# A change to a kernel

A Trainium2 kernel in raw Bass. Each change is traced through the code before it is run; then its result is given, and at the end why.

## The inputs

From the reference program:

~~~python
D_MODEL = 1024
BATCH = 1
SEQ = 256
DEPTH = 2
DEC_BATCH = 8
DEC_SEQ = 4
PAST_LEN = 1024
PAGE_SIZE = 128
C_CONV = 512
CONV_W = 31
N_HEADS = 8
N_KV = 2
HG = N_HEADS // N_KV
HEAD_DIM = 64
CMP_LEN = 32
CMP_STRIDE = 16
CMP_HID = 64
SLC_BLK = 64
N_SEL = 16
WINDOW = 512
ROPE_THETA = 10000.0
WIN_QBLK = 128
SLC_QBLK = 64
D_FF = ((-(-8 * D_MODEL // 3) + 255) // 256) * 256
ALPHA = (2.0 * DEPTH) ** 0.25
BETA = (8.0 * DEPTH) ** -0.25
LN_EPS = 1e-5
MASK_VALUE = -1e30
FORCE_SCORE = 1e4
KV_W = N_KV * HEAD_DIM
SPLIT_SIZES = (C_CONV, C_CONV, N_HEADS * HEAD_DIM, KV_W, KV_W, KV_W, KV_W, KV_W, KV_W, 3 * N_HEADS, D_MODEL, D_MODEL)
D_IN = sum(SPLIT_SIZES)
SCALE = HEAD_DIM ** -0.5
kernel_name = 'hybrid_conformer_nsa_decode_step'
~~~

The reference program's inputs, by name, type and shape:

~~~text
x_prompt: float32 [1, 256, 1024]
x_sample: float32 [8, 4, 1024]
cache_cmp_k: float32 [2, 80, 128, 2, 64]
cache_cmp_v: float32 [2, 80, 128, 2, 64]
cache_slc_k: float32 [2, 80, 128, 2, 64]
cache_slc_v: float32 [2, 80, 128, 2, 64]
state_win_k: float32 [2, 8, 512, 2, 64]
state_win_v: float32 [2, 8, 512, 2, 64]
state_conv: float32 [2, 8, 30, 512]
page_table: int32 [8, 8]
w_in: float32 [2, 1024, 4376]
cmp_pe_k: float32 [2, 32, 64]
cmp_w1_k: float32 [2, 32, 64, 64]
cmp_w2_k: float32 [2, 64, 64]
cmp_pe_v: float32 [2, 32, 64]
cmp_w1_v: float32 [2, 32, 64, 64]
cmp_w2_v: float32 [2, 64, 64]
conv_w: float32 [2, 31, 512]
conv_b: float32 [2, 512]
conv_ln_g: float32 [2, 512]
conv_ln_b: float32 [2, 512]
w_conv_out: float32 [2, 512, 1024]
w_attn_out: float32 [2, 512, 1024]
w_o: float32 [2, 1024, 1024]
ln1_g: float32 [2, 1024]
ln1_b: float32 [2, 1024]
w_gate: float32 [2, 1024, 2816]
w_up: float32 [2, 1024, 2816]
w_down: float32 [2, 2816, 1024]
ln2_g: float32 [2, 1024]
ln2_b: float32 [2, 1024]
~~~

## The kernel

This version passes the check below. Parts that the changes do not touch are left out, as marked.

~~~python
from contextlib import ExitStack
import numpy as np
import concourse.bass as bass
from concourse import mybir
F32 = mybir.dt.float32
F32R = mybir.dt.float32r
I32 = mybir.dt.int32
ALU = mybir.AluOpType
ACT = mybir.ActivationFunctionType
AX = mybir.AxisListType.X
P = 128
DEPTH, D_MODEL, SEQ, DEC_B, DEC_T = 2, 1024, 256, 8, 4
TOK = SEQ + DEC_B * DEC_T
TOKX = TOK + 2
# ... lines 15 to 26 left out
KD = D_MODEL // P
KC = C_CONV // P
KF = D_FF // P
NCMP_P = (SEQ - CMP_LEN) // STRIDE + 1
NCMP_S = (PAST + DEC_T - CMP_LEN) // STRIDE + 1
PAGES = PAST // PAGE
HALF = SEQ // P
TAIL = CONV_W - 1
CH_IN = 8 + 6 + 4 + 16
CH_MIX = KD
CH_WO = KD
# ... lines 38 to 40 left out
O_MIX = CH_IN
O_WO = O_MIX + 2 * KD
O_GU = O_WO + KD
O_DOWN = O_GU + 2 * KF
OUTS = O_DOWN + KD
SLOTS = 3
PAIRS = 3
AHEAD = SLOTS + PAIRS
EARLY = 18
FIRST_GU = CH_IN + CH_MIX + CH_WO
LEAD = EARLY + PAIRS
PG_SLOTS = 3
SMALL = {}
# ... lines 54 to 56 left out
    SMALL[_n] = slice(_at, _at + _w)
# ... lines 58 to 61 left out
for _n, _w in [("ident", P), ("turn", P), ("mean_c", P), ("group", P), ("cos", TOK), ("sin", TOK),
               ("causal", 2 * P), ("cmp_mask", HALF * 16), ("seen", HALF), ("new_mask", 2 * NEW), ("win_mask", 4),
               ("head", 8), ("spread", 2 * P), ("own_kv", 2), ("block", 14), ("masked", 14)]:
# ... lines 65 to 71 stand in the diff
def make_constants():
# ... lines 73 to 107 left out
def decoder_kernel(nc, xT, consts, page_table, weights, small, w1, w2, cmp_pages, slc_pages, win, past_u,
                   yT, kv_out, p_conv_out, s_conv_out, win_out):
    with ExitStack() as ctx:
        def tile(name, *free):
            return ctx.enter_context(nc.sbuf_tensor(name, [P] + list(free), F32))
        class Signal:
            def __init__(self, name, per_layer, unit=1, ahead=True):
                self.ahead = ahead
                self.sem, self.per_layer, self.unit, self.name = ctx.enter_context(nc.semaphore(name)), per_layer, unit, name
                self.count = 0
            def __call__(self, layer, k):
                assert (-self.per_layer if self.ahead else 0) < k <= self.per_layer, (self.name, k)
                return self.sem, layer * (self.per_layer * self.unit) + (self.per_layer * self.ahead + k) * self.unit
            def up(self, instruction):
                self.count += 1
                instruction.then_inc(self.sem, self.unit)
                return self.count
            def begin(self, eng):
                eng.sem_inc(self.sem, self.per_layer * self.unit)
            def end(self):
                assert self.count == self.per_layer, (self.name, self.count, self.per_layer)
        x_hi = ctx.enter_context(nc.sbuf_tensor("x_hi", [P, KD, TOKX], F32R))
        x_lo = ctx.enter_context(nc.sbuf_tensor("x_lo", [P, KD, TOKX], F32R))
# ... lines 131 to 140 left out
        resv = res[:, :].rearrange("p (k t) -> p k t", k=KD)
        sqv = sq[:, :].rearrange("p (k t) -> p k t", k=KD)
        u_p = tile("u_p", KC, TAIL + TOK)
# ... lines 144 to 149 left out
        nsa_hi = ctx.enter_context(nc.sbuf_tensor("nsa_hi", [P, KD, 24], F32R))
        nsa_lo = ctx.enter_context(nc.sbuf_tensor("nsa_lo", [P, KD, 24], F32R))
        conv_hi = nc.alloc_sbuf_tensor_at("conv_hi", [P, KC, TOK], F32R, offset=hid_at + 4 * 2 * KD * TOK)
        conv_lo = nc.alloc_sbuf_tensor_at("conv_lo", [P, KC, TOK], F32R, offset=nc.sbuf_base)
        u_s = tile("u_s", KC, DEC_B, TAIL + DEC_T)
# ... lines 155 to 160 stand in the diff
        k_raw = sq[:, 0:2 * TOK].rearrange("p (c t) -> p c t", c=2)
# ... lines 162 to 169 left out
        xc = sq[:, 576:1120].rearrange("p (a s n) -> p a s n", a=2, s=8)
# ... lines 171 to 179 left out
        rstd = sig_u[:, 1]
        sums = sig_u[:, 0]
        mean_sb = sqv[:, 1]
# ... lines 183 to 188 stand in the diff
        unit_top, unit_share, unit_total = tile("unit_top", 2, 8), tile("unit_share", 2, 8), tile("unit_total", 2, 8)
        imp = tile("imp", 2, 16)
# ... lines 191 to 196 stand in the diff
        w2_sb = tile("w2_sb", 2, 64)
        wch = tile("wch", SLOTS, 8, P)
        w_hi = ctx.enter_context(nc.sbuf_tensor("w_hi", [P, PAIRS, 8, P], F32R))
# ... lines 200 to 205 stand in the diff
        bank = [ctx.enter_context(nc.psum_tensor("proj%d" % i, [P, 512], F32)) for i in range(2)]
        ps_s = ctx.enter_context(nc.psum_tensor("ps_s", [P, 2, 512], F32))
        ps_w = ctx.enter_context(nc.psum_tensor("ps_w", [P, 512], F32))
        ps_t = ctx.enter_context(nc.psum_tensor("ps_t", [P, 2, 512], F32))
        ps_o = ctx.enter_context(nc.psum_tensor("ps_o", [P, 512], F32))
        ps_m = ps_t[:, 0, :]
# ... lines 212 to 215 left out
        seed_ps, mean_ps, square_ps = ps_o[:, 0:TOK], ps_s[:, 0, 0:TOK], ps_s[:, 1, 0:TOK]
# ... lines 217 to 228 stand in the diff
        pe_emb = [s(n).rearrange("p (c w) -> p c w", c=KD) for n in ("pek", "pev")]
# ... lines 230 to 237 left out
        kv_stored = Signal("kv_stored", 1, 16)
        conv_stored = Signal("conv_stored", 2, 16)
        win_stored = Signal("win_stored", 2, 16)
        out_done = Signal("out_done", OUTS)
# ... lines 242 to 259 left out
        out_read = [Signal("out_read%d" % i, OUTS // 2) for i in range(2)]
        ACT_ORDER, DVE_ORDER, POOL_ORDER = 256, 512, 64
        act_order = Signal("act_order", ACT_ORDER)
# ... lines 263 to 269 left out
        x_hi_ready = Signal("x_hi_ready", 3 * KD)
# ... lines 271 to 278 left out
        sd_ready = Signal("sd_ready", 3)
        swish_ready = Signal("swish_ready", 1)
        gexp1 = Signal("gexp1", 2)
        gwin_ready = Signal("gwin_ready", 2)
        gexp2 = Signal("gexp2", 2)
        gpt_act = Signal("gpt_act", 2)
        uexp = Signal("uexp", 8)
        upt_ready = Signal("upt_ready", 8)
        ax_ready = Signal("ax_ready", 4)
        x_ready = Signal("x_ready", 2 * KD)
        ffn_tanh = Signal("ffn_tanh", KF)
        dve_order = Signal("dve_order", DVE_ORDER)
# ... lines 291 to 301 left out
        normed = Signal("normed", 10)
        nsa_ready = Signal("nsa_ready", 1)
        x_lo_ready = Signal("x_lo_ready", 3 * KD)
# ... lines 305 to 314 left out
        spread_read = Signal("spread_read", 1)
        gneg1 = Signal("gneg1", 2)
        gimp = Signal("gimp", 2)
        gneg2 = Signal("gneg2", 2)
        gp_ready = Signal("gp_ready", 2)
        gpt_dve = Signal("gpt_dve", 2)
        gcopy_ready = Signal("gcopy_ready", 2)
        gm_read = Signal("gm_read", 2)
        go_ready = Signal("go_ready", 2)
        us_read = Signal("us_read", 8)
        uneg = Signal("uneg", 8)
        up_ready = Signal("up_ready", 8)
# ... lines 327 to 332 stand in the diff
        table_in = ctx.enter_context(nc.semaphore("table_in"))
        zeroed = ctx.enter_context(nc.semaphore("zeroed"))
        carrier_pe = ctx.enter_context(nc.semaphore("carrier_pe"))
        carrier_act = ctx.enter_context(nc.semaphore("carrier_act"))
        carrier_sp = ctx.enter_context(nc.semaphore("carrier_sp"))
        y_stored = ctx.enter_context(nc.semaphore("y_stored"))
# ... lines 339 to 379 left out
        block = ctx.enter_context(nc.Block())
        @block.sync
        def _(sp):
            for sig in chunk_in + [small_in, w1_in]:
                sig.begin(sp)
            def wait_alone(sem, value):
                sp.wait_ge(sem, value)
                sp.sem_inc(carrier_sp, 1)
# ... lines 388 to 419 left out
            def lead(layer, first):
                for j in range(LEAD):
                    load_chunk(layer, j)
                    if j == 0 and first:
# ... lines 424 to 431 stand in the diff
                    if j == SLOTS and first:
                        sp.wait_ge(table_in, 16)
# ... lines 434 to 474 left out
            body(DEPTH - 1, False)
# ... lines 476 to 482 stand in the diff
            sp.wait_ge(*conv_stored(DEPTH - 1, 2))
            sp.wait_ge(*win_stored(DEPTH - 1, 2))
        @block.gpsimd
        def _(pool):
# ... lines 487 to 508 left out
            lo_ready.count = 0
# ... lines 510 to 516 stand in the diff
                    return w.unsqueeze(2).unsqueeze(3).broadcast_to([P, KC, DEC_B, DEC_T])
                def do(i):
                    pool.wait_ge(*pool_order(layer, pool_order.up(i)))
# ... lines 520 to 523 left out
                        do(nc.gpsimd.tensor_tensor(out, out, tap_s[:], ALU.add))
                conv_s_ready.up(nc.gpsimd.tensor_tensor(out, out, tap_weight(s("conv_b")), ALU.add))
                def center_half():
                    pool.wait_ge(*mean_copied(layer, 2))
                    for c in range(SEED, KD, 2):
                        two = resv[:, c:c + 2]
                        half_centered.up(nc.gpsimd.tensor_tensor(two, two, mean_sb.unsqueeze(1).broadcast_to([P, 2, TOK]), ALU.subtract))
                for n in range(EARLY + PAIRS, CHUNKS):
# ... lines 532 to 541 left out
        def _(pe):
# ... lines 543 to 547 left out
            def start_out(layer, o):
# ... lines 549 to 572 stand in the diff
            def down(layer, n):
                ps = start_out(layer, O_DOWN + n)
# ... lines 575 to 620 left out
            def features_end(layer, which, step):
# ... lines 622 to 626 left out
                if step == 1:
                    pe.wait_ge(*squared(layer, 2 + 6 * which + 5))
                    mm(square_ps, k("mean_c"), sqv[:, KD - 2], start=False, stop=False)
                    pe.wait_ge(*block_shifted(layer, which, KD - 1))
                    stat_done.up(mm(mean_ps, k("mean_c"), resv[:, KD - 1], start=False, stop=True))
# ... lines 632 to 640 stand in the diff
                    pe.wait_ge(*xc_ready(layer, 1))
                    pe.wait_ge(*upt_ready(layer, 0))
# ... lines 643 to 782 left out
            def group_turn(layer, gr):
                pe.wait_ge(*gcopy_ready(layer, gr + 1))
# ... lines 785 to 795 stand in the diff
                    last = mm(dst, nsa_hi[:, kb], x_lo[:, kb, 0:TOK], start=False, stop=kb == KD - 1)
# ... lines 797 to 804 left out
                def turn(i):
                    o = (10, 12, 14, 15, 16, 17)[i]
# ... lines 807 to 812 stand in the diff
                    turned.up(mm(turn_ps[i][:, 0:TOK], k("turn"), src, start=True, stop=True))
# ... lines 814 to 900 left out
# ... lines 901 to 932 stand in the diff
                signal, count = last_use(user)
                act.wait_ge(*signal(layer, count - back * signal.per_layer))
                hi_ready.up(nc.scalar.activation(w_hi[:, n % PAIRS].rearrange("p k n -> p (k n)"),
                                                 wch[:, n % SLOTS].rearrange("p k n -> p (k n)"), ACT.Copy))
            def do(out, in_, func, sig=None, wait=True, **kw):
                i = nc.scalar.activation(out, in_, func, **kw)
                sig = sig or act_order
                n = sig.up(i)
                if wait:
                    act.wait_ge(*sig(now["layer"], n))
            def read_out(o, out, func, wait=False, **kw):
                act.wait_ge(*out_done(now["layer"], o + 1))
                i = nc.scalar.activation(out, bank[o % 2][:, 0:TOK], func, **kw)
                i.then_inc(out_read[o % 2].sem, 1)
# ... lines 947 to 1000 left out
            def features_square(layer, which, n):
                act.wait_ge(*block_shifted(layer, which, 2 * n if n < 2 else n + 2))
                if n < 2:
                    do((sqv[:, 0:2], second_squares)[n], resv[:, 2 * n:2 * n + 2], ACT.Square, squared, wait=False)
                else:
                    do((third_squares[:, 0], third_squares[:, 1], sqv[:, KD - 2], sqv[:, KD - 1])[n - 2], resv[:, n + 2], ACT.Square,
# ... lines 1007 to 1019 stand in the diff
# ... lines 1020 to 1055 left out
            def load_page(layer, i, j):
                slot = i % PG_SLOTS
                if j == 0:
                    user, back = before(i, 8, PG_SLOTS)
                    sig, count = page_user(user)
                    act.wait_ge(*sig(layer, count - back * sig.per_layer))
                    act.sem_inc(carrier_act, 1)
                page = act.value_load(table[0:1, bass.ds((i % 4) * 2 * PAGES + j, 1)], min_val=0, max_val=POOL - 1)
                act.dma_start(pg[:, slot, bass.ds(j, 1)], cmp_pages[bass.ds(layer, 1), bass.ds(page, 1)].rearrange(
                    "a b p n -> p (a b) n")).then_inc(pages_in[slot].sem, 16)
# ... lines 1066 to 1072 left out
            with layers(act) as layer:
# ... lines 1074 to 1085 left out
                def fill_out():
# ... lines 1087 to 1100 stand in the diff
                for o, dst in zip(range(8, 18), [kv[:, KCR], kv[:, VCR], k_raw[:, 0], kv[:, VSL], k_raw[:, 1], kv[:, VWI]]
# ... lines 1102 to 1140 left out
                fill_out()
# ... lines 1142 to 1148 stand in the diff
                do(sq[:, 0:KC * TOK], conv.rearrange("p k t -> p (k t)"), ACT.Tanh, swish_ready)
# ... lines 1150 to 1203 left out
                for which in range(2):
# ... lines 1205 to 1233 left out
                    else:
                        high_part(layer, FIRST_GU + PAIRS)
                        for i in range(KF):
# ... lines 1237 to 1241 left out
                            if i:
                                high_part(layer, FIRST_GU + 2 * i + PAIRS)
# ... lines 1244 to 1250 stand in the diff
                            do(hid_hi[:, i], product_ps, ACT.Copy, hid_hi_ready, wait=False)
                        do(warm[:], eps[:, 0:1], ACT.Sqrt, wait=False)
                        n = SEED
# ... lines 1254 to 1299 stand in the diff
                if wait:
                    dve.wait_ge(*sig(now["layer"], n))
            def read_out(o, i, wait=True):
                i.then_inc(out_read[o % 2].sem, 1)
                if wait:
                    dve.wait_ge(*out_read[o % 2](now["layer"], o // 2 + 1))
            def convolve(n):
                for _ in range(n):
                    c, tap = next(now["taps"])
                    so_far, in_ = tap_ps[:, c % 2], u_p[:, c, tap:tap + SEQ]
                    out = conv[:, c, 0:SEQ] if tap == CONV_W - 1 else so_far
                    if tap or c >= 2:
                        dve.wait_ge(*dve_order(now["layer"], now["tap_at"][c if tap else c - 2]))
                    if tap:
                        i = v.scalar_tensor_tensor(out=out, in0=in_, scalar=conv_w[:, c, tap:tap + 1], in1=so_far, op0=ALU.mult, op1=ALU.add)
                    else:
                        i = v.tensor_scalar(out, in_, conv_w[:, c, 0:1], s("conv_b")[:, c:c + 1], ALU.mult, ALU.add)
                    if (c, tap) == (KC - 1, CONV_W - 1):
                        do(i, conv_ready)
                    else:
                        do(i, wait=False)
                        now["tap_at"][c] = dve_order.count
# ... lines 1322 to 1368 left out
            def scale(two):
                do(v.tensor_tensor(two, two, rstd.unsqueeze(1).broadcast_to([P, 2, TOK]), ALU.mult), normed, wait=False)
# ... lines 1371 to 1375 left out
            def features_in(layer, which, low):
# ... lines 1377 to 1383 left out
                for n in range(KD):
# ... lines 1385 to 1408 left out
                    if n == 6:
                        do(v.tensor_tensor(sums, sum_ps, resv[:, 6], ALU.add), sum_ready)
# ... lines 1411 to 1417 stand in the diff
                dve.wait_ge(*stat_done(layer, 3 * which + 5))
                do(v.scalar_tensor_tensor(out=out, in0=square_ps, scalar=0.5, in1=sqv[:, 0], op0=ALU.mult, op1=ALU.subtract), var_ready)
            def center(c):
# ... lines 1421 to 1443 stand in the diff
                pr, pc = unit_probs(u)
# ... lines 1445 to 1498 left out
                do(v.scalar_tensor_tensor(out=imp[:, 0, 0:14], in0=ps_g[:, 0:14], scalar=share[:, 0:1], in1=k("block"), op0=ALU.is_equal, op1=ALU.mult))
                do(v.tensor_reduce(share[:, 1:2], imp[:, 0, 0:14], AX, ALU.max))
                do(v.scalar_tensor_tensor(out=drop[:, 1:15], in0=k("block"), scalar=share[:, 1:2], in1=k("masked"), op0=ALU.is_equal, op1=ALU.mult))
# ... lines 1502 to 1535 left out
            with layers(dve) as layer:
# ... lines 1537 to 1561 stand in the diff
                do(v.tensor_scalar(x_hi[:, :, TOK:TOK + 1], g1, -1.0, None, ALU.mult), wait=False)
                do(v.tensor_copy(x_hi[:, :, TOK + 1:TOKX], b1))
# ... lines 1564 to 1574 stand in the diff
# ... lines 1575 to 1582 left out
                    do(v.tensor_tensor(dst, src, k("cos"), ALU.mult))
# ... lines 1584 to 1681 left out
                def add_x(n):
                    blocks = slice(2 * n, 2 * n + 2)
# ... lines 1684 to 1690 stand in the diff
                    if n:
                        dve.wait_ge(*mixed_ready(layer, n))
# ... lines 1693 to 1698 left out
                low_mixed(KD - 1)
# ... lines 1700 to 1711 stand in the diff
                def unshift(o, sums_at, out):
                    dve.wait_ge(*out_done(layer, o + 1))
                    do(v.tensor_copy(sums_at, bank[o % 2][:, TOK:TOKX]))
                    read_out(o, v.scalar_tensor_tensor(out=out, in0=mean_sb, scalar=sums_at[:, 0:1], in1=bank[o % 2][:, 0:TOK],
# ... lines 1716 to 1721 stand in the diff
                    if i == 0:
                        dve.wait_ge(*sd_ready(layer, 2))
# ... lines 1724 to 1733 left out
                    dve.wait_ge(*ffn_tanh(layer, i + 1))
                    do(v.scalar_tensor_tensor(out=both, in0=tanh_ps, scalar=1.0, in1=gate_n, op0=ALU.add, op1=ALU.mult))
# ... lines 1736 to 1749 stand in the diff
# ... lines 1750 to 1819 left out
~~~

## The check

Each version is built for the chip and then run in the instruction-level simulator with its race detector on. The run must end, and the outputs must be finite and agree with the reference within bounds. A version can fail by a data race, a semaphore race, a deadlock, NaN or inf, wrong values, a read of memory that it has not written, or a refusal by the build. The simulator fills memory that was never written with NaN and refuses most reads of bytes that still belong to an earlier tile.

## Change 1, to the kernel above

~~~diff
--- before.py
+++ after.py
@@ -65,7 +65,8 @@
     CONST[_n] = slice(_at, _at + _w)
     _at += _w
 N_CONST = _at
-STEADY = {"norm": 29, "block": 2}
+RAW = 2 * KC
+ACT_PAGES = {o: 2 if o < 10 else 1 for o in range(6, EARLY)}
 def unit_of(u):
     return u // HALF, u % HALF
 C_WIN, C_NW, C_CMP, C_NS, C_SLC, C_END = 0, 512, 544, 608, 640, 1664
@@ -155,6 +156,8 @@
         sig_u = tile("sig_u", 2, TOK)
         attn_hi, attn_lo = (nc.alloc_sbuf_tensor_at("attn_" + n, [P, HG, TOK], F32R, offset=nc.sbuf_base + i * 4 * HG * TOK)
                             for i, n in enumerate(("hi", "lo")))
+        xr_hi = nc.alloc_sbuf_tensor_at("xr_hi", [P, KD, TOKX], F32R, offset=nc.sbuf_base)
+        xr_lo_a = nc.alloc_sbuf_tensor_at("xr_lo_a", [P, 5, TOKX], F32R, offset=nc.sbuf_base + 4 * KD * TOKX)
         q_raw = tile("q_raw", HG, TOK)
         q_rot = tile("q_rot", HG, TOK)
         group_rows = sq[:, 13 * P:14 * P]
@@ -183,6 +186,7 @@
         shifted_g, normed_g, gate_n, both = q_raw[:, 0], q_raw[:, 1], q_raw[:, 2], q_raw[:, 3]
         shifted_u = q_rot[:, 0]
         sd = sqv[:, 2]
+        rstd_sb = sqv[:, 4]
         sums_of = tile("sums_of", 3, 2)
         alpha_gb = tile("alpha_gb", 2 * KD)
         top = tile("top", 8)
@@ -191,6 +195,7 @@
         drop = tile("drop", 16)
         eps = tile("eps", 1)
         warm = tile("warm", 1)
+        gb2 = tile("gb2", 2 * KD)
         cst = tile("cst", N_CONST)
         vp_cmp = cst[:, CONST["spread"]][:, 0:P]
         sm = tile("sm", N_SMALL)
@@ -200,6 +205,7 @@
         w_lo = ctx.enter_context(nc.sbuf_tensor("w_lo", [P, PAIRS, 8, P], F32R))
         tap_s = res[:, KD * TOK - KC * NEW:].rearrange("p (c b t) -> p c b t", c=KC, b=DEC_B)
         hid_lo = nc.alloc_sbuf_tensor_at("hid_lo", [P, KF, TOK], F32R, offset=nc.sbuf_base + 4 * 2 * PAGES * 2 * P)
+        xr_lo_b = nc.alloc_sbuf_tensor_at("xr_lo_b", [P, 3, TOKX], F32R, offset=nc.sbuf_base + 4 * (2 * PAGES * 2 * P + KF * TOK))
         pg = tile("pg", PG_SLOTS, 2 * PAGES, 2 * P)
         wn = tile("wn", 4, 2 * WINDOW)
         table = ctx.enter_context(nc.sbuf_tensor("table", [1, DEC_B * PAGES], I32))
@@ -217,12 +223,15 @@
         sum_ps = ps_w[:, 0:TOK]
         mixed_ps = [ps_s[:, 0, 0:TOK], ps_s[:, 1, 0:TOK], ps_t[:, 0, 0:TOK], ps_t[:, 1, 0:TOK]]
         second_squares, third_squares = ps_t[:, :, 0:TOK], ps_s[:, :, 0:TOK]
+        fixed_ps, gate_ps = ps_t[:, 0, 0:TOK], ps_t[:, 1, 0:TOK]
         rstd_ps, tanh_ps, up_ps, product_ps = ps_w[:, 0:TOK], ps_o[:, 0:TOK], ps_g[:, 0:TOK], ps_s[:, 1, 0:TOK]
         SEED = KD // 2
         def k(name):
             return cst[:, CONST[name]]
         def s(name):
             return sm[:, SMALL[name]]
+        def xr_lo(c):
+            return xr_lo_a[:, c] if c < 5 else xr_lo_b[:, c - 5]
         conv_w = s("conv_w").rearrange("p (c w) -> p c w", c=KC)
         nsa = s("nsa").rearrange("p (c w) -> p c w", c=KD)
         w1_sb = gate_b.rearrange("p k t -> p (k t)")[:, 0:2 * KD * P].rearrange("p (a c w) -> p a c w", a=2, c=KD)
@@ -327,6 +336,14 @@
         uo_ready = Signal("uo_ready", 8)
         mixed_ready = Signal("mixed_ready", KD)
         half_centered = Signal("half_centered", 2)
+        raw_hi_ready = Signal("raw_hi_ready", KD)
+        raw_lo_ready = Signal("raw_lo_ready", KD)
+        sm_free = Signal("sm_free", 1)
+        rstd_ready = Signal("rstd_ready", 1)
+        rstd_copied = Signal("rstd_copied", 1)
+        gate_fixed = Signal("gate_fixed", KC)
+        gate_tanh = Signal("gate_tanh", KC)
+        u_taken = Signal("u_taken", KC)
         x_in = [ctx.enter_context(nc.semaphore(f"x_in{half}")) for half in range(2)]
         first_hi = ctx.enter_context(nc.semaphore("first_hi"))
         const_in = ctx.enter_context(nc.semaphore("const_in"))
@@ -424,8 +441,8 @@
                         for half in range(2):
                             blocks = slice(half * KD // 2, (half + 1) * KD // 2)
                             sp.dma_start(resv[:, blocks], xT[:, blocks]).then_inc(x_in[half], 16)
-                    if j == (SLOTS - 1 if first else SLOTS + 1):
-                        wait_alone(*x_ready(layer, 0))
+                    if j == (SLOTS - 1 if first else 0):
+                        wait_alone(*sm_free(layer, 0))
                         small_in.up(sp.dma_start(sm[:], small[bass.ds(layer, 1)].rearrange("a p n -> p (a n)")))
                         if first:
                             load_past(layer)
@@ -476,7 +493,7 @@
             for j in range(PAIRS):
                 load_chunk(DEPTH, j, DEPTH - 1)
             for c in range(0, KD, 2):
-                sp.wait_ge(*x_ready(DEPTH - 1, KD + c + 2))
+                sp.wait_ge(*x_ready(DEPTH, c + 2))
                 sp.dma_start(yT[:, c:c + 2], resv[:, c:c + 2]).then_inc(y_stored, 16)
             sp.wait_ge(y_stored, 16 * KD // 2)
             sp.wait_ge(*kv_stored(DEPTH - 1, 1))
@@ -510,7 +527,8 @@
             with layers(pool) as layer:
                 for n in range(PAIRS, EARLY + PAIRS):
                     low_part(layer, n)
-                pool.wait_ge(*out_read[1](layer, KC))
+                pool.wait_ge(*u_taken(layer, KC))
+                pool.wait_ge(*x_lo_ready(layer, KD))
                 pool.wait_ge(*small_in(layer, 1))
                 out = conv[:, :, SEQ:TOK].rearrange("p c (b t) -> p c b t", b=DEC_B)
                 def tap_weight(w):
@@ -549,24 +567,24 @@
                 assert o == state["out"]
                 state["out"] += 1
                 pe.wait_ge(*out_read[o % 2](layer, o // 2))
-                return bank[o % 2][:, 0:TOKX if O_GU <= o < O_DOWN else TOK]
+                return bank[o % 2][:, 0:TOKX if O_GU <= o < O_DOWN or o < RAW else TOK]
             def project_x(layer, o, j, first):
                 x = (mix_hi, mix_lo) if O_WO <= o < O_GU else (x_hi, x_lo)
-                n = TOKX if O_GU <= o < O_DOWN else TOK
+                n = TOKX if O_GU <= o < O_DOWN or o < RAW else TOK
                 ps = start_out(layer, o)
                 pe.wait_ge(*lo_ready(layer, j + 1))
                 hi, lo = w_hi[:, j % PAIRS], w_lo[:, j % PAIRS]
                 for kb in range(KD):
+                    if o == 0:
+                        pe.wait_ge(*raw_lo_ready(layer, kb + 1 - KD))
                     if first is not None:
                         pe.wait_ge(*x_lo_ready(layer, first + kb + 1))
+                    x_h, x_l = (xr_hi[:, kb], xr_lo(kb)) if o < RAW else (x[0][:, kb], x[1][:, kb])
                     if o in (EARLY - 2, EARLY - 1):
                         compress_rows(layer, o - (EARLY - 2), kb)
-                    mm(ps, hi[:, kb], x[0][:, kb, 0:n], start=kb == 0, stop=False)
-                    mm(ps, lo[:, kb], x[0][:, kb, 0:n], start=False, stop=False)
-                    last = mm(ps, hi[:, kb], x[1][:, kb, 0:n], start=False, stop=kb == KD - 1)
-                    if first == -KD and kb < KD - 1:
-                        for _ in range(STEADY["block"]):
-                            mm(ps_m[:, 0:TOK], hi[:, kb], x_hi[:, kb, 0:TOK], start=True, stop=True)
+                    mm(ps, hi[:, kb], x_h[:, 0:n], start=kb == 0, stop=False)
+                    mm(ps, lo[:, kb], x_h[:, 0:n], start=False, stop=False)
+                    last = mm(ps, hi[:, kb], x_l[:, 0:n], start=False, stop=kb == KD - 1)
                     if o == O_GU:
                         features_end(layer, 0, kb)
                 out_done.up(last)
@@ -632,9 +650,6 @@
                 if step == 2:
                     pe.wait_ge(*squared(layer, 2 + 6 * which + 6))
                     stat_done.up(mm(square_ps, k("mean_c"), sqv[:, KD - 1], start=False, stop=True))
-            def keep_busy(n):
-                for _ in range(n):
-                    mm(ps_m[:, 0:P], k("mean_c"), k("cos")[:, 0:P], start=True, stop=True)
             def compress_rows(layer, c, sp_):
                 if c == 0 and sp_ == 0:
                     pe.wait_ge(*w1_in(layer, 2))
@@ -785,11 +800,12 @@
                 gout_turned.up(pe.transpose(ps_o[:, P:2 * P], group_rows, k("ident")))
             with layers(pe) as layer:
                 state["out"] = 0
-                for o in range(8):
-                    project_x(layer, o, o, -KD if o == 0 else None)
+                for o in range(RAW):
+                    project_x(layer, o, o, None)
                 pe.wait_ge(*nsa_ready(layer, 1))
                 pe.wait_ge(*uo_ready(layer, 0))
                 for kb in range(KD):
+                    pe.wait_ge(*x_lo_ready(layer, kb + 1))
                     dst = ps_o[0:24, 0:TOK]
                     mm(dst, nsa_hi[:, kb], x_hi[:, kb, 0:TOK], start=kb == 0, stop=False)
                     mm(dst, nsa_lo[:, kb], x_hi[:, kb, 0:TOK], start=False, stop=False)
@@ -807,6 +823,7 @@
                     pe.wait_ge(*out_read[o % 2](layer, o // 2 + 1))
                     if i == 0:
                         pe.wait_ge(*gates_read(layer, 1))
+                        pe.wait_ge(*u_taken(layer, KC))
                     if i >= 2:
                         pe.wait_ge(*roped(layer, i - 1))
                     src = k_raw[:, i] if i < 2 else q_raw[:, i - 2]
@@ -901,32 +918,31 @@
                 for n in range(KD):
                     branch_out(layer, KD + n)
                 for n in range(KD):
-                    project_x(layer, O_WO + n, CH_IN + CH_MIX + n, 0 if n == 0 else None)
+                    project_x(layer, O_WO + n, CH_IN + CH_MIX + n, KD if n == 0 else None)
                     if n == SEED:
                         features_seed(layer, 0)
                 for n in range(2 * KF):
-                    project_x(layer, O_GU + n, FIRST_GU + n, KD if n == 0 else None)
+                    project_x(layer, O_GU + n, FIRST_GU + n, 2 * KD if n == 0 else None)
                 for n in range(KD):
                     down(layer, n)
                     if n == SEED:
                         features_seed(layer, 1)
                 for step in range(3):
                     features_end(layer, 1, step)
-                keep_busy(STEADY["norm"])
             for sig in (out_done, down_used, gates_turned, gout_turned, gates_done, turned, v_turned, h_done, w2_done, stat_done, spread_done, gm_done, gs_done,
                         gsum_done, gt_done, gpv_done, us_done, ut_done, upv_done):
                 sig.end()
         @block.scalar
         def _(act):
             owned = (act_order, conv_hi_ready, attn_hi_ready, hid_hi_ready, gates_act, hi_ready, x_hi_ready, gates_read, xc_ready, v_ready, h1_ready, hsq_ready, hth_ready, cmp_ready, squared, mean_squared, mean_copied, sd_ready,
-                     swish_ready, gexp1, gwin_ready, gexp2, gpt_act, uexp, upt_ready, ax_ready, x_ready, ffn_tanh)
+                     swish_ready, gexp1, gwin_ready, gexp2, gpt_act, uexp, upt_ready, ax_ready, x_ready, ffn_tanh, raw_hi_ready, rstd_copied, gate_tanh)
             for sig in owned + (out_read[0], out_read[1], kv_stored, conv_stored, win_stored):
                 sig.begin(act)
             act.dma_start(table[:], page_table).then_inc(table_in, 16)
             now = {}
             def first_high(c):
                 act.wait_ge(x_in[c // (KD // 2)], 16)
-                nc.scalar.activation(x_hi[:, c, 0:TOK], resv[:, c], ACT.Copy).then_inc(first_hi, 1)
+                nc.scalar.activation(xr_hi[:, c, 0:TOK], resv[:, c], ACT.Copy).then_inc(first_hi, 1)
             def high_part(layer, n):
                 user, back = before(n, CHUNKS, PAIRS)
                 act.wait_ge(*chunk_in[n % SLOTS](layer, n // SLOTS + 1))
@@ -1007,13 +1023,22 @@
                        squared, wait=False)
             def features_high(layer, c):
                 do(x_hi[:, c, 0:TOK], resv[:, c], ACT.Copy, x_hi_ready, wait=False, scale=s("g1")[:, c:c + 1])
+            def features_raw(layer, c):
+                do(xr_hi[:, c, 0:TOK], resv[:, c], ACT.Copy, raw_hi_ready, wait=False, scale=gb2[:, c:c + 1])
+            def affine(layer, pair):
+                act.wait_ge(*normed(layer, pair + 1))
+                for c in (2 * pair, 2 * pair + 1):
+                    do(resv[:, c], resv[:, c], ACT.Identity, x_ready, wait=False, scale=gb2[:, c:c + 1], bias=gb2[:, KD + c:KD + c + 1])
+            def features_rounded(layer, pair):
+                for c in (2 * pair, 2 * pair + 1):
+                    act.wait_ge(*x_ready(layer, c + 1))
+                    do(x_hi[:, c, 0:TOK], resv[:, c], ACT.Copy, x_hi_ready, wait=False)
             def features_root(layer, which):
                 act.wait_ge(*stat_done(layer, 3 * which + 4))
                 do(sqv[:, 0], mean_ps, ACT.Square, mean_squared, wait=False, scale=0.5)
                 do(mean_sb, mean_ps, ACT.Copy, mean_copied, wait=False, scale=0.5)
                 act.wait_ge(*var_ready(layer, which + 1))
-                deviation = rstd if which else sd
-                do(deviation, deviation, ACT.Sqrt, sd_ready, bias=eps[:, 0:1])
+                do(sd, sd, ACT.Sqrt, sd_ready, bias=eps[:, 0:1])
             def unit_act(layer, u, part):
                 n = P * (unit_of(u)[1] + 1)
                 pr, pc = unit_probs(u)
@@ -1087,14 +1112,37 @@
                     fill_high(fill_read())
                 def chunk_read(o):
                     high_part(layer, o + PAIRS)
-                    if EARLY - 2 * PAGES <= o:
-                        load_page(layer, 2, o - (EARLY - 2 * PAGES))
-                for n in range(KC):
+                    for j in range(ACT_PAGES.get(o, 0)):
+                        load_page(layer, 2, j + sum(ACT_PAGES[p] for p in ACT_PAGES if p < o))
+                def gate(n):
+                    act.wait_ge(*gate_fixed(layer, n + 1))
                     if n >= 2:
-                        act.wait_ge(*out_read[1](layer, n - 1))
-                    read_out(2 * n, sig_u[:, n % 2], ACT.Tanh, scale=0.5)
-                    chunk_read(2 * n)
-                    chunk_read(2 * n + 1)
+                        act.wait_ge(*u_taken(layer, n - 1))
+                    do(sig_u[:, n % 2], gate_ps, ACT.Tanh, gate_tanh, wait=False, scale=0.5, bias=sums_of[:, 2, n % 2:n % 2 + 1])
+                act.wait_ge(*rstd_ready(layer, 0))
+                do(rstd_sb, rstd_ps, ACT.Copy, rstd_copied, wait=False)
+                act.wait_ge(*out_done(layer, 1))
+                chunk_read(0)
+                affine(layer, 0)
+                gate(0)
+                features_rounded(layer, 0)
+                act.wait_ge(*out_done(layer, 2))
+                chunk_read(1)
+                affine(layer, 1)
+                features_rounded(layer, 1)
+                chunk_read(2)
+                affine(layer, 2)
+                gate(1)
+                features_rounded(layer, 2)
+                chunk_read(3)
+                affine(layer, 3)
+                features_rounded(layer, 3)
+                chunk_read(4)
+                gate(2)
+                chunk_read(5)
+                chunk_read(6)
+                gate(3)
+                chunk_read(7)
                 act.wait_ge(*gates_done(layer, 1))
                 do(gates_f[0:24], ps_o[0:24, 0:TOK], ACT.Tanh, gates_act, scale=0.5)
                 act.wait_ge(*kv_stored(layer, 0))
@@ -1142,7 +1190,7 @@
                 conv_root(layer)
                 do(warm[:], eps[:, 0:1], ACT.Exp, wait=False)
                 group_act(layer, 0, 0)
-                act.wait_ge(*normed(layer, 2))
+                act.wait_ge(*normed(layer, 6))
                 for c in range(KC):
                     do(conv[:, c], conv[:, c], ACT.Identity, scale=half_gb[:, c:c + 1], bias=half_gb[:, KC + c:KC + c + 1], wait=c == KC - 1)
                 fill_out()
@@ -1244,7 +1292,7 @@
                             high_part(layer, FIRST_GU + 2 * i + PAIRS + 1)
                             if 2 <= i < 2 + KD:
                                 c = i - 2
-                                act.wait_ge(*normed(layer, 3 + c // 2))
+                                act.wait_ge(*normed(layer, 7 + c // 2))
                                 do(resv[:, c], resv[:, c], ACT.Identity, x_ready, scale=alpha_gb[:, c:c + 1],
                                    bias=alpha_gb[:, KD + c:KD + c + 1], wait=False)
                             act.wait_ge(*hid_ready(layer, i + 1))
@@ -1254,46 +1302,54 @@
                         for c in range(CH_DOWN - 1):
                             if n < KD - 1 and 8 * c + 7 >= KF * (n + 1) + 8:
                                 if n == SEED:
-                                    features_square(layer, 1, 0)
-                                    features_square(layer, 1, 1)
+                                    act.wait_ge(*sm_free(layer, 1))
+                                    act.wait_ge(*kv_stored(layer, 1))
+                                    for pair in range(2):
+                                        features_square(layer, 1, pair)
+                                        features_raw(layer, 2 * pair)
+                                        features_raw(layer, 2 * pair + 1)
                                 features_square(layer, 1, n - 2)
+                                features_raw(layer, n)
                                 n += 1
                             j = CHUNKS - CH_DOWN + PAIRS + c
                             high_part(*((layer, j) if j < CHUNKS else (layer + 1, j - CHUNKS)))
                         assert n == KD - 1
                         features_square(layer, 1, n - 2)
+                        features_raw(layer, n)
                         features_root(layer, 1)
                         high_part(layer + 1, 2)
-                        gn, bn = s("g2"), s("b2")
-                        for c in range(KD):
-                            if c % 2 == 0:
-                                act.wait_ge(*normed(layer, 7 + c // 2))
-                            do(resv[:, c], resv[:, c], ACT.Identity, x_ready, scale=gn[:, c:c + 1], bias=bn[:, c:c + 1], wait=False)
-                            if c:
-                                act.wait_ge(*x_ready(layer, KD + c))
-                                do(x_hi[:, c - 1, 0:TOK], resv[:, c - 1], ACT.Copy, x_hi_ready, wait=False)
-                        act.wait_ge(*x_ready(layer, 2 * KD))
-                        do(x_hi[:, KD - 1, 0:TOK], resv[:, KD - 1], ACT.Copy, x_hi_ready, wait=True)
                         do(warm[:], eps[:, 0:1], ACT.Tanh, wait=False)
                 act.sem_inc(act_order.sem, ACT_ORDER - act_order.count)
                 act_order.count = ACT_ORDER
             for sig in owned:
                 sig.end()
+            now["layer"] = DEPTH
+            act_order.count = x_ready.count = 0
+            for pair in range(KD // 2):
+                affine(DEPTH, pair)
         @block.vector
         def _(dve):
             v = nc.vector
             owned = (dve_order, conv_lo_ready, attn_lo_ready, hid_lo_ready, nsa_ready, x_lo_ready, x_sum, conv_ready, roped, qs_ready, hs_ready, hin_ready, hg_ready, centered, shifted, var_ready, sum_ready, square_sum_ready, normed, conv_act, gate_normed, hid_ready,
-                     spread_read, gneg1, gm_read, gimp, gneg2, gp_ready, gpt_dve, gcopy_ready, go_ready, us_read, uneg, up_ready, uo_ready, mixed_ready)
+                     spread_read, gneg1, gm_read, gimp, gneg2, gp_ready, gpt_dve, gcopy_ready, go_ready, us_read, uneg, up_ready, uo_ready, mixed_ready, raw_lo_ready, sm_free, rstd_ready, gate_fixed, u_taken)
             for sig in owned:
-                if sig is not x_lo_ready:
+                if sig not in (raw_lo_ready, rstd_ready):
                     sig.begin(dve)
-            dve.sem_inc(x_lo_ready.sem, 2 * KD)
+            now = {"layer": 0}
+            v.memset(mean_ps, 0.0)
+            v.memset(rstd_ps, 1.0).then_inc(rstd_ready.sem, 1)
+            v.memset(gb2[:, 0:KD], 1.0)
+            v.memset(gb2[:, KD:2 * KD], 0.0)
+            dve.wait_ge(*dve_order(0, dve_order.up(v.memset(mean_sb, 0.0))))
+            zero = mean_sb[:, 0:2 * KD].rearrange("p (k n) -> p k n", n=2)
+            v.tensor_copy(xr_hi[:, :, TOK:TOKX], zero)
+            v.tensor_copy(xr_lo_a[:, :, TOK:TOKX], zero[:, 0:5])
+            v.tensor_copy(xr_lo_b[:, :, TOK:TOKX], zero[:, 5:KD])
             for c in range(KD):
                 dve.wait_ge(x_in[c // (KD // 2)], 16)
                 dve.wait_ge(first_hi, c + 1)
-                v.tensor_tensor(x_lo[:, c, 0:TOK], resv[:, c], x_hi[:, c, 0:TOK].bitcast(F32), ALU.subtract).then_inc(x_lo_ready.sem, 1)
+                v.tensor_tensor(xr_lo(c)[:, 0:TOK], resv[:, c], xr_hi[:, c, 0:TOK].bitcast(F32), ALU.subtract).then_inc(raw_lo_ready.sem, 1)
             dve.wait_ge(zeroed, 1)
-            now = {}
             def do(i, sig=None, wait=True):
                 sig = sig or dve_order
                 n = sig.up(i)
@@ -1411,7 +1467,10 @@
                         squares_in(third_squares, 4)
                         do(v.tensor_tensor(sqv[:, 0], sqv[:, 0], sqv[:, 1], ALU.add), square_sum_ready)
                         low(3)
-                for c in range(4, KD):
+                        if which:
+                            low(4)
+                            low(5)
+                for c in range(6 if which else 4, KD):
                     low(c)
             def take_variance(layer, which, out):
                 dve.wait_ge(*mean_copied(layer, which + 1))
@@ -1421,23 +1480,13 @@
                 two = resv[:, c:c + 2]
                 do(v.scalar_tensor_tensor(out=two, in0=mean_ps.unsqueeze(1).broadcast_to([P, 2, TOK]), scalar=-0.5, in1=two,
                                           op0=ALU.mult, op1=ALU.add))
-            def features_norm(layer, low):
-                take_variance(layer, 1, rstd)
-                center(0)
-                dve.wait_ge(*sd_ready(layer, 3))
-                do(v.reciprocal(rstd, rstd))
-                scale(resv[:, 0:2])
-                center(2)
-                scale(resv[:, 2:4])
-                low(0)
-                low(1)
-                dve.wait_ge(*half_centered(layer, 1))
-                scale(resv[:, 4:6])
-                low(2)
-                dve.wait_ge(*half_centered(layer, 2))
-                scale(resv[:, 6:8])
-                for c in range(3, KD):
-                    low(c)
+            def norm_pair(layer, pair):
+                two = resv[:, 2 * pair:2 * pair + 2]
+                if pair < 2:
+                    center(2 * pair)
+                else:
+                    dve.wait_ge(*half_centered(layer, pair - 3))
+                do(v.tensor_tensor(two, two, rstd_ps.unsqueeze(1).broadcast_to([P, 2, TOK]), ALU.mult), normed, wait=False)
             def unit_first(layer, u):
                 t = unit_of(u)[1]
                 n = P * (t + 1)
@@ -1537,25 +1586,56 @@
                 now["layer"] = layer
                 dve.wait_ge(*past_in(layer, 1))
                 dve.wait_ge(*conv_stored(layer, 0))
+                def unshift_raw(o, sums_at):
+                    dve.wait_ge(*out_done(layer, o + 1))
+                    do(v.tensor_copy(sums_at, bank[o % 2][:, TOK:TOKX]))
+                    read_out(o, v.scalar_tensor_tensor(out=fixed_ps, in0=mean_sb, scalar=sums_at[:, 0:1], in1=bank[o % 2][:, 0:TOK],
+                                                       op0=ALU.mult, op1=ALU.add))
+                def fix_gate(c):
+                    unshift_raw(2 * c, sums_of[:, 0])
+                    do(v.tensor_scalar(sums_of[:, 2, c % 2:c % 2 + 1], sums_of[:, 0, 1:2], 0.5, None, ALU.mult), wait=False)
+                    do(v.tensor_tensor(gate_ps, fixed_ps, rstd_sb, ALU.mult), gate_fixed)
                 def take_u(c):
-                    dve.wait_ge(*out_read[0](layer, c + 1))
+                    unshift_raw(2 * c + 1, sums_of[:, 1])
+                    do(v.tensor_tensor(fixed_ps, fixed_ps, rstd_sb, ALU.mult))
+                    dve.wait_ge(*gate_tanh(layer, c + 1))
                     su = sig_u[:, c % 2]
                     do(v.tensor_scalar(su, su, 0.5, 0.5, ALU.mult, ALU.add))
-                    o = 2 * c + 1
-                    dve.wait_ge(*out_done(layer, o + 1))
-                    do(v.tensor_tensor(u_p[:, c, TAIL:TAIL + SEQ], bank[1][:, 0:SEQ], su[:, 0:SEQ], ALU.mult), wait=False)
-                    read_out(o, v.tensor_tensor(u_s[:, c, :, TAIL:], bank[1][:, SEQ:TOK].rearrange("p (b t) -> p b t", b=DEC_B),
-                                                su[:, SEQ:TOK].rearrange("p (b t) -> p b t", b=DEC_B), ALU.mult))
+                    bias = sums_of[:, 1, 1:2]
+                    do(v.scalar_tensor_tensor(out=u_p[:, c, TAIL:TAIL + SEQ], in0=fixed_ps[:, 0:SEQ], scalar=bias, in1=su[:, 0:SEQ],
+                                              op0=ALU.add, op1=ALU.mult), wait=False)
+                    do(v.scalar_tensor_tensor(out=u_s[:, c, :, TAIL:], in0=fixed_ps[:, SEQ:TOK].rearrange("p (b t) -> p b t", b=DEC_B),
+                                              scalar=bias, in1=su[:, SEQ:TOK].rearrange("p (b t) -> p b t", b=DEC_B),
+                                              op0=ALU.add, op1=ALU.mult), u_taken)
+                def low_features(c):
+                    dve.wait_ge(*x_hi_ready(layer, c + 1))
+                    do(v.tensor_tensor(x_lo[:, c, 0:TOK], resv[:, c], x_hi[:, c, 0:TOK].bitcast(F32), ALU.subtract), x_lo_ready, wait=False)
                 now["taps"] = iter([(c, tap) for c0 in (0, 2) for tap in range(CONV_W) for c in (c0, c0 + 1)])
                 now["tap_at"] = {}
+                dve.wait_ge(*raw_lo_ready(layer, 0))
+                norm_pair(layer, 0)
+                dve.wait_ge(*rstd_copied(layer, 1))
+                fix_gate(0)
+                norm_pair(layer, 1)
                 take_u(0)
+                norm_pair(layer, 2)
+                fix_gate(1)
+                norm_pair(layer, 3)
                 take_u(1)
+                for c in range(4):
+                    low_features(c)
+                fix_gate(2)
+                for c in range(4, KD):
+                    low_features(c)
+                take_u(2)
                 dve.wait_ge(*small_in(layer, 1))
-                for c in range(2):
-                    do(v.tensor_copy(xc[:, c, :, 32:34], pe_emb[c]), wait=False)
                 nsa_f = s("nsa").rearrange("p (c w) -> p c w", c=KD)
                 do(v.tensor_copy(nsa_hi[:], nsa_f))
                 do(v.tensor_tensor(nsa_lo[:], nsa_f, nsa_hi[:].bitcast(F32), ALU.subtract), nsa_ready)
+                fix_gate(3)
+                take_u(3)
+                for c in range(2):
+                    do(v.tensor_copy(xc[:, c, :, 32:34], pe_emb[c]), wait=False)
                 do(v.tensor_scalar(half_gb[:], sm[:, SMALL["cg"].start:SMALL["cb"].stop], 0.5, None, ALU.mult))
                 do(v.tensor_scalar(alpha_gb[:], sm[:, SMALL["g1"].start:SMALL["b1"].stop], ALPHA, None, ALU.mult))
                 g1, b1 = s("g1").unsqueeze(2), s("b1").unsqueeze(2)
@@ -1564,11 +1644,7 @@
                 do(v.scalar_tensor_tensor(out=x_lo[:, :, TOK:TOK + 1], in0=g1, scalar=-1.0, in1=x_hi[:, :, TOK:TOK + 1].bitcast(F32),
                                           op0=ALU.mult, op1=ALU.subtract), wait=False)
                 do(v.tensor_tensor(x_lo[:, :, TOK + 1:TOKX], b1, x_hi[:, :, TOK + 1:TOKX].bitcast(F32), ALU.subtract), wait=False)
-                convolve(8)
-                take_u(2)
-                convolve(10)
-                take_u(3)
-                convolve(26)
+                convolve(44)
                 dve.wait_ge(const_in, 16)
                 dve.wait_ge(*gates_read(layer, 1))
                 do(v.tensor_scalar(gates[:], gates[:], 0.5, 0.5, ALU.mult, ALU.add))
@@ -1684,7 +1760,7 @@
                     do(v.tensor_tensor(resv[:, blocks], x_hi[:, blocks, 0:TOK].bitcast(F32), x_lo[:, blocks, 0:TOK].bitcast(F32), ALU.add),
                        x_sum, wait=False)
                 def low_mixed(c):
-                    dve.wait_ge(*x_hi_ready(layer, c + 1))
+                    dve.wait_ge(*x_hi_ready(layer, KD + c + 1))
                     do(v.tensor_tensor(mix_lo[:, c], mixed_ps[c % 4], mix_hi[:, c].bitcast(F32), ALU.subtract), x_lo_ready, wait=False)
                 for n in range(KD):
                     o = O_MIX + KD + n
@@ -1700,12 +1776,23 @@
                 for n in range(4):
                     add_x(n)
                 def low_shifted(c):
-                    dve.wait_ge(*x_hi_ready(layer, KD + c + 1))
+                    dve.wait_ge(*x_hi_ready(layer, 2 * KD + c + 1))
                     do(v.scalar_tensor_tensor(out=x_lo[:, c, 0:TOK], in0=resv[:, c], scalar=s("g1")[:, c:c + 1],
                                               in1=x_hi[:, c, 0:TOK].bitcast(F32), op0=ALU.mult, op1=ALU.subtract), x_lo_ready, wait=False)
-                def low_features(c):
-                    dve.wait_ge(*x_hi_ready(layer, 2 * KD + c + 1))
-                    do(v.tensor_tensor(x_lo[:, c, 0:TOK], resv[:, c], x_hi[:, c, 0:TOK].bitcast(F32), ALU.subtract), x_lo_ready, wait=False)
+                def low_raw(c):
+                    dve.wait_ge(*raw_hi_ready(layer, c + 1))
+                    do(v.scalar_tensor_tensor(out=xr_lo(c)[:, 0:TOK], in0=resv[:, c], scalar=gb2[:, c:c + 1],
+                                              in1=xr_hi[:, c, 0:TOK].bitcast(F32), op0=ALU.mult, op1=ALU.subtract), raw_lo_ready, wait=False)
+                def raw_columns():
+                    dve.wait_ge(*kv_stored(layer, 1))
+                    g2, b2 = gb2[:, 0:KD].unsqueeze(2), gb2[:, KD:2 * KD].unsqueeze(2)
+                    do(v.tensor_scalar(xr_hi[:, :, TOK:TOK + 1], g2, -1.0, None, ALU.mult), wait=False)
+                    do(v.tensor_copy(xr_hi[:, :, TOK + 1:TOKX], b2))
+                    for lo, blocks in ((xr_lo_a, slice(0, 5)), (xr_lo_b, slice(5, KD))):
+                        do(v.scalar_tensor_tensor(out=lo[:, :, TOK:TOK + 1], in0=g2[:, blocks], scalar=-1.0,
+                                                  in1=xr_hi[:, blocks, TOK:TOK + 1].bitcast(F32), op0=ALU.mult, op1=ALU.subtract), wait=False)
+                        do(v.tensor_tensor(lo[:, :, TOK + 1:TOKX], b2[:, blocks], xr_hi[:, blocks, TOK + 1:TOKX].bitcast(F32), ALU.subtract),
+                           wait=False)
                 def low_hidden(i):
                     dve.wait_ge(*hid_hi_ready(layer, i + 1))
                     do(v.tensor_tensor(hid_lo[:, i], product_ps, hid_hi[:, i].bitcast(F32), ALU.subtract), hid_lo_ready)
@@ -1716,6 +1803,7 @@
                                                        op0=ALU.mult, op1=ALU.add))
                 features_in(layer, 0, low_shifted)
                 take_variance(layer, 0, sd)
+                do(v.tensor_copy(gb2[:], sm[:, SMALL["g2"].start:SMALL["b2"].stop]), sm_free)
                 for i in range(KF):
                     o = O_GU + 2 * i
                     unshift(o, sums_of[:, i % 2], shifted_g)
@@ -1736,14 +1824,20 @@
                     do(v.scalar_tensor_tensor(out=product_ps, in0=up_ps, scalar=sums_of[:, 2, 1:2], in1=both, op0=ALU.add, op1=ALU.mult),
                        hid_ready)
                 low_hidden(KF - 1)
-                dve.wait_ge(*x_ready(layer, KD))
-                features_in(layer, 1, lambda c: None)
-                features_norm(layer, low_features)
-                dve.wait_ge(*x_lo_ready(layer, 3 * KD))
+                raw_columns()
+                dve.wait_ge(*x_ready(layer, 2 * KD))
+                features_in(layer, 1, low_raw)
+                take_variance(layer, 1, sd)
+                dve.wait_ge(*sd_ready(layer, 3))
+                do(v.reciprocal(rstd_ps, sd), rstd_ready)
                 dve.sem_inc(dve_order.sem, DVE_ORDER - dve_order.count)
                 dve_order.count = DVE_ORDER
             for sig in owned:
                 sig.end()
+            now["layer"] = DEPTH
+            dve_order.count = normed.count = 0
+            for pair in range(KD // 2):
+                norm_pair(DEPTH, pair)
 def _arrange(a):
     g = {n: np.asarray(v) for n, v in a.items()}
     x = np.concatenate([g["x_prompt"].reshape(SEQ, D_MODEL), g["x_sample"].reshape(NEW, D_MODEL)])
~~~

### Trace

1. Hunks in order.
 - Constants: `STEADY` goes; `RAW = 8` and `ACT_PAGES` come.
 - Buffers: `xr_hi`, `xr_lo_a` at `nc.sbuf_base` ahead of `q_raw`; `xr_lo_b` over `pg`; `rstd_sb = sqv[:, 4]`; new tile `gb2`; `fixed_ps`, `gate_ps` in the two `ps_t` banks.
 - Signals: `raw_hi_ready`, `raw_lo_ready`, `sm_free`, `rstd_ready`, `rstd_copied`, `gate_fixed`, `gate_tanh`, `u_taken`.
 - SP: the small load waits on `sm_free`; the final store waits on `x_ready(DEPTH, c + 2)`.
 - Pool: waits on `u_taken` and `x_lo_ready`.
 - PE: outputs 0 to 7 read the raw x; `x_lo_ready` indices shift by KD; filler matmuls go.
 - ACT: `features_raw`, `affine`, `features_rounded`, `gate`; normed indices shift; a tail after the loop.
 - DVE: a preamble of memsets, `norm_pair`, `fix_gate`, a new `take_u`, `raw_columns`, `low_raw`, and a tail.

2. Does the overlay fit? `xr_hi` takes 8·290·4 = 9280 bytes and `xr_lo_a` 5·290·4 = 5800, 15080 in all. `q_raw` and `q_rot` hold 9216, so it runs on into later tiles. The declarations after them are left out, but the `kv_stored(layer, 1)` waits before the rewrites suit `kv` being there. `xr_lo_b`: hid_lo starts at 16384, is 22·288·4 = 25344 long, so `xr_lo_b` covers 41728 to 45208, inside `pg` (49152). The first kv write is ACT's read of output 8, whose `out_done` follows all eight raw projections on PE. That one closes.

3. Counts for signals without `begin`. `raw_lo_ready(0, kb + 1 - 8)` asks for kb+1, and the eight startup subtracts each add 1 to its semaphore. `rstd_ready(0, 0)` asks for 1; `v.memset(rstd_ps, 1.0).then_inc(rstd_ready.sem, 1)` gives it. Both use `.sem` directly, so Python's `count` stays 0. These balance.

4. Per-layer totals. `x_hi_ready`: 8 rounded, 8 mixed, 8 shifted = 24. `x_lo_ready`: the same 24, and it now gets `begin`. `normed`: 4 + 2 + 4 = 10, and the waits 6 and 7 + c//2 fit. `x_ready`: 8 + 8 = 16. `half_centered(layer, -1)` in layer 0 asks for 1 against a begin of 2. All balance.

5. `mean_sb` is sq 288:576 and `k_raw[:, 1]` lies on it. ACT writes `k_raw[:, 1]` at output 12. PE starts output 9 only after `out_read[1]` has four increments, the last on output 7's `scalar_tensor_tensor`, which reads `mean_sb`. Closed. `rstd_sb` at 1152:1440 avoids `xc`, which ends at 1120.

6. `gate_ps` reuse: `fix_gate(1)` comes after `take_u(0)`, which waits for `gate_tanh(layer, 1)`; the ACT read is over. `turn` waits for `u_taken(layer, KC)` before PE touches its PSUM. Closed for the printed writers.

7. `rstd_ps`: ACT's `do(rstd_sb, rstd_ps, ACT.Copy, rstd_copied, ...)` waits only for `rstd_ready(layer, 0)`. DVE's `norm_pair(layer, 0)` reads `rstd_ps` before `dve.wait_ge(*rstd_copied(layer, 1))`. Can the two reads meet? Nothing printed orders them. The Trainium skill's page on PSUM says that even ScalarE and VectorE reads collide in one bank and quadrant. This stays an open, timing-dependent hazard.

8. The preamble also has `dve.wait_ge(*dve_order(0, dve_order.up(v.memset(mean_sb, 0.0))))`. Here `up` does two things: `self.count += 1` and an increment of the semaphore. Before, `dve_order` was first used by `do`, within the layer body. Is the extra 1 taken back? `begin` gives 512. The memset brings the semaphore to 513 and the wait is for 0·512 + 512 + 1 = 513: met. Count is now 1. No printed line of the change sets `dve_order.count` to 0 before `with layers(dve) as layer`.

9. How does the body use the count? `with layers(...) as layer` cannot repeat Python text: the body is traced once, with `layer` varying (`bass.ds(layer, 1)`). `sig.end()` right after asserts that each count equals one layer's `per_layer`, which agrees. `layers` itself is left out; Pool's `lo_ready.count = 0` before its loop shows a count raised ahead being cleared by hand.

10. Run it with count 1 carried in. Let n be the body's `dve_order` increments. The first default `do` is `center(0)` in `norm_pair(layer, 0)`: count 2, wait for layer·512 + 514.
 - Layer 0: the semaphore is 513, `center(0)` makes 514: met. Every later wait matches too. The end adds `DVE_ORDER - dve_order.count` = 512 − (1 + n), for a total of 512 + 1 + n + 511 − n = 1024.
 - Layer 1: the semaphore starts at 1024. `center(0)` makes 1025. Its wait asks for 1·512 + 512 + 2 = 1026.
 The next instruction that could add 1 stands behind that wait on the same DVE queue. The only printed writers of `dve_order` are DVE's. So 1026 never comes.

11. Could the hidden `layers` clear counts on entry? Then the body would start with count 0 and the semaphore at 513; `center(0)` would wait for 513, already met, and each default wait would be one early. Successive dependent DVE operations, such as the center and the multiply on the same block, would lose their order; the skill's VectorE page says a same-engine read after write needs the semaphore. That reading does not pass either, but as a race.

12. What hangs with DVE in layer 1: `normed(1, 1)` is never reached, so ACT stops at `affine(1, 0)`; `fix_gate(0)` never frees bank 0, so PE stops at output 2; SP and Pool follow.

13. Remaining: the DVE tail resets `dve_order.count = normed.count = 0`, and `normed(DEPTH, pair + 1)` asks for 21 to 24 against 10 + 20 + 4 = 34 reached at most in order; sound by itself, but never reached.

14. Weighing: the read pairing in step 7 depends on timing, and the skipped count reset is certain on the single-trace reading that the printed asserts support. The forecast is a stall of DVE at the start of the second layer, on a semaphore at 1025 waiting for 1026; a race is the runner-up.

Verdict before the run: it deadlocks (chance of passing: 8 in 100).

### Result

The version failed with a data race.

~~~text
PsumBankConflict: PSUM bank conflict (core 0): DVE READ(ps_w) and the earlier Activation READ(ps_w) both use PSUM bank 4, partitions 0-31, and nothing orders them: the earlier instruction is Activation instruction #13 and engine DVE is only synchronized with Activation instructions through #10.
Prior Instruction I-9499 : ACT Activation wait:S[rstd_ready]>=R[Activation_tmp_9496] out=[dt.float32@sq_set+1152:[[2304, 128], [1, 288]]] in=[dt.float32@ps_w_set:[[512, 128], [1, 288]], 0, 1, 0] func=ActivationFunctionType.Copy  update:S[rstd_copied]++1
Current Instruction I-11502 : DVE TensorTensor wait:S[dve_order]>=R[DVE_tmp_11499] out=[dt.float32@res_set:[[2304, 128], [1, 576]]] in=[dt.float32@res_set:[[2304, 128], [1, 576]], dt.float32@ps_w_set:[[512, 128], [0, 2], [1, 288]]] op=AluOpType.mult  update:S[normed]++1
~~~

## Trying a fix

Step 7 found it: Activation #13 copies `rstd_ps`, DVE's I-11502 in `norm_pair(layer, 0)` reads bank 4 knowing only #10. The `rstd_copied` wait must precede that read. Also mended: step 10's carried `dve_order` count, and Pool's unordered write to `resv` against `low_raw`.

~~~diff
--- before.py
+++ after.py
@@ -350,4 +350,5 @@
         table_in = ctx.enter_context(nc.semaphore("table_in"))
         zeroed = ctx.enter_context(nc.semaphore("zeroed"))
+        mean_zeroed = ctx.enter_context(nc.semaphore("mean_zeroed"))
         carrier_pe = ctx.enter_context(nc.semaphore("carrier_pe"))
         carrier_act = ctx.enter_context(nc.semaphore("carrier_act"))
@@ -544,4 +545,5 @@
                 def center_half():
                     pool.wait_ge(*mean_copied(layer, 2))
+                    pool.wait_ge(*raw_lo_ready(layer, KD))
                     for c in range(SEED, KD, 2):
                         two = resv[:, c:c + 2]
@@ -1341,5 +1343,6 @@
             v.memset(gb2[:, 0:KD], 1.0)
             v.memset(gb2[:, KD:2 * KD], 0.0)
-            dve.wait_ge(*dve_order(0, dve_order.up(v.memset(mean_sb, 0.0))))
+            v.memset(mean_sb, 0.0).then_inc(mean_zeroed, 1)
+            dve.wait_ge(mean_zeroed, 1)
             zero = mean_sb[:, 0:2 * KD].rearrange("p (k n) -> p k n", n=2)
             v.tensor_copy(xr_hi[:, :, TOK:TOKX], zero)
@@ -1614,6 +1617,6 @@
                 now["tap_at"] = {}
                 dve.wait_ge(*raw_lo_ready(layer, 0))
+                dve.wait_ge(*rstd_copied(layer, 1))
                 norm_pair(layer, 0)
-                dve.wait_ge(*rstd_copied(layer, 1))
                 fix_gate(0)
                 norm_pair(layer, 1)
~~~

ACT's copy needs only `rstd_ready(layer, 0)`, so the earlier DVE wait makes no printed cycle. The own semaphore leaves `dve_order` at 512 and count 0 before the loop. Pool waits for 16 in layer 0, which eight startup and eight `low_raw` increments reach without Pool. The new risks are the semaphore total and left-out users of overlaid buffers; a further fault hidden behind the bank conflict weighs most. Chance of passing: 66 in 100.

The patched version failed with a data race.

~~~text
RaceCondition: Single-core race (core 0)
READ(sq) without proper synchronization with prior op WRITE(sq) which is DVE instruction #73, but this READ is only synchronized with DVE instructions through #72.
Prior Instruction I-11723 : DVE TensorCopy wait:S[u_taken]>=R[DVE_tmp_11699] out=[dt.float32@sq_set+608:[[2304, 128], [34, 8], [1, 2]]] in=[dt.float32@sm_set+360:[[392, 128], [1, 16]]]  update:S[dve_order]++1
Current Instruction I-5733 :  PE Matmult wait:S[us_read]>=R[PE_tmp_5210] out=[dt.float32@ps_w_set:[[512, 128], [1, 34]]] in=[dt.float32@sq_set+576:[[2304, 128], [1, 34]], dt.float32@hid_set+2304:[[6336, 128], [1, 128]]] start_tensor_calc=True stop_tensor_calc=False tile_size=(128, 128) tile_position=(0, 0) 
~~~

### A second try, on top of the first

The bank conflict is gone; a race that it hid now shows. I-11723 is the first `tensor_copy` of `pe_emb` into `xc[:, c, :, 32:34]`, DVE instruction #73. Matmult I-5733 reads 34 columns from sq+576, the start of `xc`, which includes those at 608, and knows DVE only through #72. PE's last printed DVE wait ahead of it is `u_taken(layer, KC)` in `turn`, and `take_u(3)` raises that count just before the copies; `xc_ready` is ACT's. Before the change the copies stood ahead of `nsa_ready`, on which PE waits before the gates. The change moved them behind `take_u(3)`. A repair can put both copies before an increment that PE already awaits. Ahead of the `nsa_hi` copy and after `small_in` restores the old cover without another wait; a wait in `compress_rows` would do too.

~~~diff
--- before.py
+++ after.py
@@ -1633,4 +1633,6 @@
                 take_u(2)
                 dve.wait_ge(*small_in(layer, 1))
+                for c in range(2):
+                    do(v.tensor_copy(xc[:, c, :, 32:34], pe_emb[c]), wait=False)
                 nsa_f = s("nsa").rearrange("p (c w) -> p c w", c=KD)
                 do(v.tensor_copy(nsa_hi[:], nsa_f))
@@ -1638,6 +1640,4 @@
                 fix_gate(3)
                 take_u(3)
-                for c in range(2):
-                    do(v.tensor_copy(xc[:, c, :, 32:34], pe_emb[c]), wait=False)
                 do(v.tensor_scalar(half_gb[:], sm[:, SMALL["cg"].start:SMALL["cb"].stop], 0.5, None, ALU.mult))
                 do(v.tensor_scalar(alpha_gb[:], sm[:, SMALL["g1"].start:SMALL["b1"].stop], ALPHA, None, ALU.mult))
~~~

Both copies now complete before `nsa_ready`, so PE's existing wait covers the columns at 608. They land in sq 576:1120, where `sd` has been read by the reciprocal, and clear of `mean_sb`, which ends at 576, and of `rstd_sb` at 1152. The number of `dve_order` increments stays the same. The run got as far as the compression, so what remains is a fault in a later part or in the second layer. Chance of passing: 66 in 100.

The patched version passed the check.

The run confirms both races gone; no run was made on a chip. Moving the `xc` copies cures theirs. The first wait also holds back `center(0)`, which does not touch `ps_w`; a wait ahead of the multiply would do. `mean_zeroed` and Pool's wait guess at left-out lines and were never tested alone. "PE's last printed DVE wait" rests on left-out call order: `turn` also waits for `roped` when `i >= 2`, and the message shows the matmul itself waiting on `us_read`, which DVE raises too. By the message, none of PE's waits covered DVE #73.

## Why change 1 failed

For the bank conflict, the deciding rule is the check's and that of the Trainium skill's PSUM page alike: two engines in one bank and quadrant conflict, reads against reads included. Nothing protected these lines before the change, because the two reads did not exist: the startup converted x directly, and `features_norm` kept `rstd` in `sig_u`, not in PSUM.

The second fault has another rule: a semaphore wait on a compute instruction's increment covers that engine's compute up to the counted increment, and nothing issued later. The `pe_emb` copies were covered by their place ahead of `nsa_ready`; they carry no signal of their own on which PE waits. Moved behind both `nsa_ready` and `u_taken`, they lost that cover, though their addresses and values stayed the same.

On a chip the first fault shows when the reads overlap: the page gives an error status and mostly wrong data for ScalarE and VectorE reads that collide. How often they would overlap here is not run.

The trace in hindsight. Step 7 found the exact pair and the rule, then left it as "an open, timing-dependent hazard". Step 14 ranked it below a layer 1 stall, as if the check needed the reads to overlap. Step 7's own "Nothing printed orders them" and the race detector named in the check settled it; the pair also comes before the stall, in layer 0.

No step followed the `pe_emb` copies into `xc`. Step 1 does not list their move behind `nsa_ready`, and step 5 compares `xc` with `rstd_sb` by address alone. The diff prints both places, so the question of which signal still covers them could have been asked.

Steps 8 to 11, the extra `dve_order` count, may describe a real further fault. It was not run alone; the patched version avoids it with `mean_zeroed`.

Step 13 miscounts: `normed(DEPTH, pair + 1)` is 2·10 + 10 + k, so 31 to 34, not 21 to 24.

Step 4 checked only the counts of `half_centered`. No step asked what orders Pool's `center_half` writes to `resv` blocks 4 to 7 after DVE's `low_raw` reads of them. A race there is likely but was not shown by a run; the patched version adds a wait for `raw_lo_ready(layer, KD)`.

To carry over. When a change makes two engines use one PSUM bank and quadrant, reads included, look for an order between the two accesses: a wait that stands before the second one, not after it. An unordered pair is already a fault under this check, whatever the timing. When a change moves a write whose own increment its reader does not await, find which later increment covered it and whether it still does.
